# Setup phase: beta/decay gate projection computed channel-major with narrow stationary weights, then transposed back to token-major inside the first head projection

A Trainium2 kernel in raw Bass, reviewed for correctness before it was run.

## The reference

~~~python
import math
import jax, jax.numpy as jnp
from jax import lax
import numpy as np
D_MODEL = 1024
BATCH = 1
SEQ = 512
DEPTH = 1
CHUNK = 64
DN_HEADS = 8
DN_HEAD_DIM = 128
DN_WIDTH = DN_HEADS * DN_HEAD_DIM
CONV_WIDTH = 4
AT_HEADS = 8
AT_HEAD_DIM = 64
AT_WIDTH = AT_HEADS * AT_HEAD_DIM
LEFT_CHUNKS = 8
BAND = LEFT_CHUNKS + 1
REL_CLIP = 256
N_EXPERTS = 64
TOP_K = 6
EXPERT_DIM = 256
SHARED_DIM = 256
ROUTED_SCALE = 2.5
MOE_BLOCK = 128
ALPHA = (2 * DEPTH) ** 0.25
BETA_INIT = (8 * DEPTH) ** -0.25
LN_EPS = 1e-5
RMS_EPS = 1e-6
L2_EPS = 1e-6
NEG_INF = -1e30
_IN_SPLITS = (DN_WIDTH, DN_WIDTH, DN_WIDTH, DN_WIDTH, DN_HEADS, DN_HEADS,
              AT_WIDTH, AT_WIDTH, AT_WIDTH, D_MODEL, D_MODEL)
IN_COLS = sum(_IN_SPLITS)
SPLIT_POINTS = tuple(int(v) for v in np.cumsum(_IN_SPLITS)[:-1])
kernel_name = "hybrid_deltanet_chunkattn_moe_deepnorm"
def layer_norm(x, g, b):
    xf = x.astype(jnp.float32)
    mu = jnp.mean(xf, axis=-1, keepdims=True)
    var = jnp.mean(jnp.square(xf - mu), axis=-1, keepdims=True)
    y = (xf - mu) * lax.rsqrt(var + LN_EPS) * g.astype(jnp.float32) + b.astype(jnp.float32)
    return y.astype(x.dtype)
def causal_depthwise_conv(x, w):
    T = x.shape[1]
    xp = jnp.pad(x, ((0, 0), (CONV_WIDTH - 1, 0), (0, 0)))
    return sum(xp[:, i:i + T] * w[i] for i in range(CONV_WIDTH))
def l2_normalize(x):
    return x * lax.rsqrt(jnp.sum(jnp.square(x), axis=-1, keepdims=True) + L2_EPS)
def delta_rule_chunked(q, k, v, g, beta):
    B, T, H, dk = q.shape
    dv = v.shape[-1]
    nc = T // CHUNK
    def chunks(a):
        return jnp.moveaxis(a.reshape(B, nc, CHUNK, H, -1), 3, 1)
    q, k, v = chunks(q), chunks(k), chunks(v)
    g = jnp.moveaxis(g.reshape(B, nc, CHUNK, H), 3, 1)
    beta = jnp.moveaxis(beta.reshape(B, nc, CHUNK, H), 3, 1)
    gc = jnp.cumsum(g, axis=-1)
    pos = jnp.arange(CHUNK)
    incl = pos[:, None] >= pos[None, :]
    strict = pos[:, None] > pos[None, :]
    decay = jnp.exp(jnp.where(incl, gc[..., :, None] - gc[..., None, :], -jnp.inf))
    kb = k * beta[..., None]
    lower = jnp.where(strict, jnp.einsum('bhnid,bhnjd->bhnij', kb, k) * decay, 0.0)
    eye = jnp.broadcast_to(jnp.eye(CHUNK, dtype=lower.dtype), lower.shape)
    t_inv = lax.linalg.triangular_solve(eye + lower, eye, left_side=True, lower=True,
                                        unit_diagonal=True)
    w = t_inv @ (kb * jnp.exp(gc)[..., None])
    u = t_inv @ (v * beta[..., None])
    qk = jnp.einsum('bhnid,bhnjd->bhnij', q, k) * decay
    q_dec = q * jnp.exp(gc)[..., None]
    k_dec = k * jnp.exp(gc[..., -1:] - gc)[..., None]
    chunk_decay = jnp.exp(gc[..., -1])
    xs = tuple(jnp.moveaxis(a, 2, 0) for a in (u, w, q_dec, qk, k_dec, chunk_decay))
    def step(S, inp):
        u_n, w_n, qd_n, qk_n, kd_n, dec_n = inp
        v_new = u_n - w_n @ S
        o_n = qd_n @ S + qk_n @ v_new
        S = S * dec_n[..., None, None] + jnp.swapaxes(kd_n, -1, -2) @ v_new
        return S, o_n
    S0 = jnp.zeros((B, H, dk, dv), jnp.float32)
    _, o = lax.scan(step, S0, xs)
    return o.transpose(1, 0, 3, 2, 4).reshape(B, T, H, dv)
def gated_deltanet(q_in, k_in, v_in, z, b_in, a_in, conv_w, a_log, dt_bias, norm_w):
    B, T, _ = q_in.shape
    qkv = jax.nn.silu(causal_depthwise_conv(jnp.concatenate([q_in, k_in, v_in], axis=-1), conv_w))
    qkv = qkv.astype(jnp.float32).reshape(B, T, 3, DN_HEADS, DN_HEAD_DIM)
    q = l2_normalize(qkv[:, :, 0]) * (DN_HEAD_DIM ** -0.5)
    k = l2_normalize(qkv[:, :, 1])
    v = qkv[:, :, 2]
    beta = jax.nn.sigmoid(b_in.astype(jnp.float32))
    g = -jnp.exp(a_log.astype(jnp.float32)) * jax.nn.softplus(a_in.astype(jnp.float32)
                                                              + dt_bias.astype(jnp.float32))
    o = delta_rule_chunked(q, k, v, g, beta)
    o = o * lax.rsqrt(jnp.mean(jnp.square(o), axis=-1, keepdims=True) + RMS_EPS)
    o = o * norm_w.astype(jnp.float32) * jax.nn.silu(z.astype(jnp.float32).reshape(o.shape))
    return o.reshape(B, T, DN_WIDTH).astype(q_in.dtype)
def chunk_band_attention(q_in, k_in, v_in, rel_table):
    B, T, _ = q_in.shape
    nc = T // CHUNK
    q = q_in.reshape(B, nc, CHUNK, AT_HEADS, AT_HEAD_DIM)
    pad = ((0, 0), (LEFT_CHUNKS, 0), (0, 0), (0, 0), (0, 0))
    k = jnp.pad(k_in.reshape(B, nc, CHUNK, AT_HEADS, AT_HEAD_DIM), pad)
    v = jnp.pad(v_in.reshape(B, nc, CHUNK, AT_HEADS, AT_HEAD_DIM), pad)
    band_idx = jnp.arange(nc)[:, None] + jnp.arange(BAND)[None, :]
    kb = k[:, band_idx].reshape(B, nc, BAND * CHUNK, AT_HEADS, AT_HEAD_DIM)
    vb = v[:, band_idx].reshape(B, nc, BAND * CHUNK, AT_HEADS, AT_HEAD_DIM)
    scores = jnp.einsum('bnqhd,bnkhd->bhnqk', q, kb).astype(jnp.float32) * (AT_HEAD_DIM ** -0.5)
    q_pos = jnp.arange(CHUNK)
    k_pos = jnp.arange(BAND * CHUNK) - LEFT_CHUNKS * CHUNK
    rel = jnp.clip(k_pos[None, :] - q_pos[:, None], -REL_CLIP, REL_CLIP) + REL_CLIP
    bias = rel_table.astype(jnp.float32)[:, rel]
    key_valid = jnp.repeat(band_idx >= LEFT_CHUNKS, CHUNK, axis=1)
    scores = jnp.where(key_valid[None, None, :, None, :], scores + bias[None, :, None], NEG_INF)
    p = jax.nn.softmax(scores, axis=-1).astype(vb.dtype)
    o = jnp.einsum('bhnqk,bnkhd->bnqhd', p, vb)
    return o.reshape(B, T, AT_WIDTH)
def moe_ffn(x, router_w, router_bias, w_gate_up, w_down, ws_gate_up, ws_down):
    B, T, D = x.shape
    N = B * T
    xt = x.reshape(N, D)
    scores = jax.nn.sigmoid((xt @ router_w).astype(jnp.float32))
    _, sel = lax.top_k(scores + router_bias.astype(jnp.float32), TOP_K)
    wsel = jnp.take_along_axis(scores, sel, axis=-1)
    wsel = wsel / jnp.sum(wsel, axis=-1, keepdims=True) * ROUTED_SCALE
    nk = N * TOP_K
    flat_e = sel.reshape(nk)
    flat_t = jnp.repeat(jnp.arange(N, dtype=jnp.int32), TOP_K)
    flat_w = wsel.reshape(nk)
    order = jnp.argsort(flat_e)
    e_s, t_s, w_s = flat_e[order], flat_t[order], flat_w[order]
    counts = jnp.bincount(flat_e, length=N_EXPERTS)
    start = jnp.cumsum(counts) - counts
    padded = (counts + MOE_BLOCK - 1) // MOE_BLOCK * MOE_BLOCK
    pend = jnp.cumsum(padded)
    pstart = pend - padded
    dest = pstart[e_s] + (jnp.arange(nk) - start[e_s])
    n_blocks = -(-(nk + N_EXPERTS * (MOE_BLOCK - 1)) // MOE_BLOCK)
    n_rows = n_blocks * MOE_BLOCK
    row_tok = jnp.full((n_rows,), N, jnp.int32).at[dest].set(t_s)
    row_w = jnp.zeros((n_rows,), jnp.float32).at[dest].set(w_s)
    blk_e = jnp.minimum(jnp.searchsorted(pend, jnp.arange(n_blocks) * MOE_BLOCK, side='right'),
                        N_EXPERTS - 1)
    x_pad = jnp.concatenate([xt, jnp.zeros((1, D), xt.dtype)], axis=0)
    def block_fn(args):
        tok, wt, e = args
        gu = x_pad[tok] @ w_gate_up[e]
        h = jax.nn.silu(gu[:, :EXPERT_DIM]) * gu[:, EXPERT_DIM:]
        return (h @ w_down[e]) * wt[:, None]
    y_rows = lax.map(block_fn, (row_tok.reshape(n_blocks, MOE_BLOCK),
                                row_w.reshape(n_blocks, MOE_BLOCK), blk_e))
    routed = jax.ops.segment_sum(y_rows.reshape(n_rows, D), row_tok, num_segments=N + 1)[:N]
    gus = xt @ ws_gate_up
    shared = (jax.nn.silu(gus[:, :SHARED_DIM]) * gus[:, SHARED_DIM:]) @ ws_down
    return (routed.astype(x.dtype) + shared).reshape(B, T, D)
def setup_inputs(seed: int = 0) -> dict:
    key = jax.random.key(seed)
    ks = jax.random.split(key, 24)
    L, D = DEPTH, D_MODEL
    nrm = jax.random.normal
    dt = jnp.exp(jax.random.uniform(ks[4], (L, DN_HEADS)) * (math.log(0.1) - math.log(0.001))
                 + math.log(0.001))
    return {
        'x': nrm(ks[0], (BATCH, SEQ, D), jnp.float32),
        'w_in': nrm(ks[1], (L, D, IN_COLS), jnp.float32) * D ** -0.5,
        'conv_w': nrm(ks[2], (L, CONV_WIDTH, 3 * DN_WIDTH), jnp.float32) * CONV_WIDTH ** -0.5,
        'a_log': jnp.log(jax.random.uniform(ks[3], (L, DN_HEADS), jnp.float32, 1.0, 16.0)),
        'dt_bias': dt + jnp.log(-jnp.expm1(-dt)),
        'dn_norm_w': 1.0 + 0.02 * nrm(ks[5], (L, DN_HEAD_DIM), jnp.float32),
        'rel_table': 0.5 * nrm(ks[6], (L, AT_HEADS, 2 * REL_CLIP + 1), jnp.float32),
        'w_branch_a': nrm(ks[7], (L, DN_WIDTH, D), jnp.float32) * DN_WIDTH ** -0.5,
        'w_branch_b': nrm(ks[8], (L, AT_WIDTH, D), jnp.float32) * AT_WIDTH ** -0.5,
        'w_out': nrm(ks[9], (L, D, D), jnp.float32) * D ** -0.5 * BETA_INIT,
        'ln1_g': 1.0 + 0.02 * nrm(ks[10], (L, D), jnp.float32),
        'ln1_b': 0.02 * nrm(ks[11], (L, D), jnp.float32),
        'router_w': nrm(ks[12], (L, D, N_EXPERTS), jnp.float32) * D ** -0.5,
        'router_bias': 0.01 * nrm(ks[13], (L, N_EXPERTS), jnp.float32),
        'expert_w_gate_up': nrm(ks[14], (L, N_EXPERTS, D, 2 * EXPERT_DIM), jnp.float32) * D ** -0.5,
        'expert_w_down': nrm(ks[15], (L, N_EXPERTS, EXPERT_DIM, D), jnp.float32)
                         * EXPERT_DIM ** -0.5 * BETA_INIT,
        'shared_w_gate_up': nrm(ks[16], (L, D, 2 * SHARED_DIM), jnp.float32) * D ** -0.5,
        'shared_w_down': nrm(ks[17], (L, SHARED_DIM, D), jnp.float32) * SHARED_DIM ** -0.5 * BETA_INIT,
        'ln2_g': 1.0 + 0.02 * nrm(ks[18], (L, D), jnp.float32),
        'ln2_b': 0.02 * nrm(ks[19], (L, D), jnp.float32),
    }
def reference(x, w_in, conv_w, a_log, dt_bias, dn_norm_w, rel_table, w_branch_a, w_branch_b,
              w_out, ln1_g, ln1_b, router_w, router_bias, expert_w_gate_up, expert_w_down,
              shared_w_gate_up, shared_w_down, ln2_g, ln2_b):
    for l in range(DEPTH):
        proj = x @ w_in[l]
        dq, dk, dv, dz, db, da, aq, ak, av, ga, gb = jnp.split(proj, SPLIT_POINTS, axis=-1)
        ya = gated_deltanet(dq, dk, dv, dz, db, da, conv_w[l], a_log[l], dt_bias[l],
                            dn_norm_w[l]) @ w_branch_a[l]
        yb = chunk_band_attention(aq, ak, av, rel_table[l]) @ w_branch_b[l]
        mix = (jax.nn.sigmoid(ga) * ya + jax.nn.sigmoid(gb) * yb) @ w_out[l]
        x = layer_norm(ALPHA * x + mix, ln1_g[l], ln1_b[l])
        ffn = moe_ffn(x, router_w[l], router_bias[l], expert_w_gate_up[l], expert_w_down[l],
                      shared_w_gate_up[l], shared_w_down[l])
        x = layer_norm(ALPHA * x + ffn, ln2_g[l], ln2_b[l])
    return x
_drawn_inputs = setup_inputs
def setup_inputs(seed=0):
    import zlib
    import numpy as np
    out = dict(_drawn_inputs(seed))
    spreads = {}
    factors = {'dn_norm_w': 2.776, 'ln2_g': 2.908, 'ln2_b': 2.842}
    for name, (base, spread) in spreads.items():
        noise = np.random.default_rng([zlib.crc32(name.encode()), seed]).standard_normal(out[name].shape)
        drawn = base * np.exp(spread * noise) if base else spread * noise
        out[name] = __import__('jax').numpy.asarray(drawn.astype(out[name].dtype))
    for name, factor in factors.items():
        out[name] = (out[name] * factor).astype(out[name].dtype)
    return out
~~~

## The kernel before

This version passed the check below.

Parts that the change does not touch are left out, as marked.

~~~python
import itertools
from contextlib import ExitStack
import concourse.bass as bass
from concourse import mybir
F32 = mybir.dt.float32
F32R = mybir.dt.float32r
BF16 = mybir.dt.bfloat16
I32 = mybir.dt.int32
ALU = mybir.AluOpType
ACT = mybir.ActivationFunctionType
AX = mybir.AxisListType
P = 128
D = 1024
SEQ = 512
KC = D // P
TT = SEQ // P
HEADS = 8
CONV = 4
LEVELS = 7
HB = P // 2
AHEADS = 8
AD = 64
AW = AHEADS * AD
CLIP = 256
ACHUNK = 64
NE = 64
TOPK = 6
ED = 256
BLK = 64
NBLK = SEQ // BLK
MAXOVER = SEQ * TOPK // BLK
GROUP = 4
LISTS = NE + MAXOVER + GROUP
OOB = float(1 << 20)
SUMS = 2 * SEQ
GU_PARTS = 2
PARTS = 3
ROUTED_SCALE = 2.5
ALPHA = 2.0 ** 0.25
LN_EXP = "natural_log_exp_and_others"
SIGMOID = "sigmoid_and_others"
SILU = "silu_and_others"
GS = 11
LN_EPS = 1e-5
RMS_EPS = 1e-6
L2_EPS = 1e-6
NEG = -1e30
Q0, K0, V0, Z0 = 0, D, 2 * D, 3 * D
BA0 = 4 * D
AQ0 = BA0 + 2 * HEADS
AK0 = AQ0 + AW
AV0 = AK0 + AW
GA0 = AV0 + AW
GB0 = GA0 + D
class Memory:
    def __init__(self, nc, ctx):
        self.nc, self.ctx, self.allocated = nc, ctx, []
    def sb(self, name, shape, dt=F32):
        return self.ctx.enter_context(self.nc.sbuf_tensor(name, shape, dt))
    def sem(self, name):
        self.allocated.append(self.nc.alloc_semaphore(name))
        return self.allocated[-1]
    def sems(self, name, n):
        return [self.sem(f"{name}{i}") for i in range(n)]
def run_phase(nc, phase, *args):
    with ExitStack() as ctx:
        mem = Memory(nc, ctx)
        phase(nc, mem, *args)
        nc.clear_and_free_semaphores(mem.allocated)
        nc.all_engine_barrier()
def setup_phase(nc, mem, T, ps, x, w_in, conv_w, a_log, dt_bias, dn_norm_w):
    zero_done = mem.sem("zero_done")
    const_ready = mem.sem("const_ready")
    pool_step = mem.sem("pool_step")
    x_in = mem.sems("x_in", TT)
    small_in = mem.sem("small_in")
    ba_in = mem.sem("ba_in")
    xT_psum = mem.sems("xT_psum", TT)
    xT_copied = mem.sems("xT_copied", TT)
    ba_psum = mem.sem("ba_psum")
    ba_copied = mem.sem("ba_copied")
    cum_psum = mem.sem("cum_psum")
    gates_act = mem.sem("gates_act")
    gates_dve = mem.sem("gates_dve")
    gates_ready = mem.sem("gates_ready")
    cw_psum = mem.sem("cw_psum")
    cw_ready = mem.sem("cw_ready")
    gc_psum, gc_ready = mem.sem("gc_psum"), mem.sem("gc_ready")
    ident, upper, ones = T["ident"], T["upper"], T["ones"]
    xs, xT, GT = T["x"], T["xT"], T["GT"]
    cw_rows, cw = T["cw_rows"], T["cw"]
    w_ba = T["w_ba"]
    gw = T["gate_work"]
    bias_row = T["bias_row"]
    masks = T["masks"]
    w_head, w_ready, proj_done = T["w_head"], T["w_ready"], T["proj_done"]
    with nc.Block() as block:
        @block.sync
        def _(sp):
            for t in range(TT):
                sp.dma_start(xs[:, t, :], x[0, t * P:(t + 1) * P, :]).then_inc(x_in[t], 16)
            for g, at in enumerate((Q0, K0, V0, Z0)):
                sp.dma_start(w_head[:, g, :, :], w_in[:, at:at + P].rearrange("(c p) n -> p c n", p=P)) \
                    .then_inc(w_ready[g], 16)
        @block.gpsimd
        def _(pool):
            steps = 0
            nc.gpsimd.memset(ones[:, :], 1.0).then_inc(pool_step, 1)
            nc.gpsimd.memset(ident[:, :], 0.0).then_inc(pool_step, 1)
            nc.gpsimd.memset(masks[:, :, :], 0.0).then_inc(pool_step, 1)
            for i, value in enumerate((L2_EPS, RMS_EPS, LN_EPS)):
                nc.gpsimd.memset(T["eps"][:, i:i + 1], value)
            steps = 3
            pool.wait_ge(pool_step, steps)
            nc.gpsimd.affine_select(out=ident[:, :], in_=ident[:, :], compare_op=ALU.not_equal, fill=1.0,
                                    base=0, pattern=[[-1, P]], channel_multiplier=1).then_inc(const_ready, 1)
            nc.gpsimd.affine_select(out=upper[:, :], in_=ones[:, :], compare_op=ALU.is_ge, fill=0.0,
                                    base=0, pattern=[[1, P]], channel_multiplier=-1).then_inc(const_ready, 1)
            for l in range(LEVELS):
                b = 1 << l
                half = masks[:, l, :].rearrange("p (m r) -> p m r", r=2 * b)[:, :, b:2 * b]
                pool.wait_ge(pool_step, steps)
                nc.gpsimd.memset(half, 1.0).then_inc(pool_step, 1)
                pool.wait_ge(pool_step, steps + 1)
                nc.gpsimd.affine_select(out=half, in_=half, compare_op=ALU.is_ge, fill=0.0, base=0,
                                        pattern=[[-2 * b, P // (2 * b)], [0, b]],
                                        channel_multiplier=1).then_inc(pool_step, 1)
                pool.wait_ge(pool_step, steps + 2)
                nc.gpsimd.affine_select(out=half, in_=half, compare_op=ALU.is_ge, fill=0.0, base=b - 1,
                                        pattern=[[2 * b, P // (2 * b)], [0, b]],
                                        channel_multiplier=-1).then_inc(pool_step, 1)
                steps += 3
        @block.tensor
        def _(pe):
            def turn_x(t):
                pe.wait_ge(x_in[t], 16)
                if t >= 2:
                    pe.wait_ge(xT_copied[t - 2], 2)
                for half in range(2):
                    for c in range(KC // 2):
                        at = half * KC // 2 + c
                        mm = nc.tensor.transpose(ps[2 * (t % 2) + half][:, c * P:(c + 1) * P], xs[:, t, at * P:(at + 1) * P],
                                                 ident[:, :])
                    mm.then_inc(xT_psum[t], 1)
            def products_ba(t):
                pe.wait_ge(xT_copied[t], 2)
                for c in range(KC):
                    mm = nc.tensor.matmul(ps[4][:, t * 16:t * 16 + 16], xT[:, c, t * P:(t + 1) * P], w_ba[:, c, :],
                                          start=(c == 0), stop=(c == KC - 1))
                return mm
            pe.wait_ge(const_ready, 2)
            turn_x(0)
            turn_x(1)
            pe.wait_ge(ba_in, 16)
            for t in range(TT):
                mm = products_ba(t)
                if t + 2 < TT:
                    turn_x(t + 2)
            mm.then_inc(ba_psum, 1)
            pe.wait_ge(small_in, 16 * 4)
            nc.tensor.transpose(ps[7][:, 0:96], cw_rows[:, :], ident[0:96, 0:96]).then_inc(cw_psum, 1)
            def projection(g):
                pe.wait_ge(w_ready[g], 16)
                for c in range(KC):
                    mm = nc.tensor.matmul(ps[g][:, :], w_head[:, g, c, :], xT[:, c, :], start=(c == 0), stop=(c == KC - 1))
                mm.then_inc(proj_done[g], 1)
            projection(0)
            pe.wait_ge(gates_ready, 1)
            nc.tensor.matmul(ps[5][:, 0:32], upper[:, :], gw[:, 4, :], start=True, stop=True)
            nc.tensor.matmul(ps[6][:, 0:32], ones[:, :], gw[:, 4, :], start=True, stop=True).then_inc(cum_psum, 1)
            projection(1)
            pe.wait_ge(gates_dve, 7)
            pe.wait_ge(cw_ready, 1)
            nc.tensor.transpose(ps[7][0:HEADS * TT, 0:P], gw[:, 0, :], ident[:, :]).then_inc(gc_psum, 1)
        @block.scalar
        def _(act):
            act.dma_start(w_ba[:, :, :], w_in[:, BA0:AQ0].rearrange("(c p) n -> p c n", p=P)).then_inc(ba_in, 16)
            act.dma_start(cw_rows[:, :], conv_w.rearrange("i (g c) -> (i g) c", c=P)).then_inc(small_in, 16)
            act.dma_start(bias_row[:, 0:HEADS], dt_bias[0:1, :].partition_broadcast(P)).then_inc(small_in, 16)
            act.dma_start(bias_row[:, HEADS:2 * HEADS], a_log[0:1, :].partition_broadcast(P)).then_inc(small_in, 16)
            act.dma_start(T["dn_w"][:, :], dn_norm_w.rearrange("a p -> p a")).then_inc(small_in, 16)
            for t in range(TT):
                act.wait_ge(xT_psum[t], 1)
                nc.scalar.copy(xT[:, 0:KC // 2, t * P:(t + 1) * P],
                               ps[2 * (t % 2)][:, :].rearrange("p (c n) -> p c n", n=P)).then_inc(xT_copied[t], 1)
            b_in = T["ba"][:, :].rearrange("p (t n) -> p n t", n=16)[:, 0:HEADS, :]
            act.wait_ge(ba_copied, 1)
            act.wait_ge(small_in, 16 * 4)
            nc.scalar.activation(gw[:, 0, :].rearrange("p (h t) -> p h t", t=TT), b_in, ACT.Exp,
                                 scale=-1.0).then_inc(gates_act, 1)
            nc.scalar.activation(bias_row[:, 2 * HEADS:3 * HEADS], bias_row[:, HEADS:2 * HEADS],
                                 ACT.Exp).then_inc(gates_act, 1)
            act.wait_ge(gates_dve, 2)
            nc.scalar.activation(gw[:, 3, :], gw[:, 2, :], ACT.Exp, scale=-1.0).then_inc(gates_act, 1)
            act.wait_ge(gates_dve, 3)
            nc.scalar.activation(gw[:, 5, :], gw[:, 3, :], ACT.Ln).then_inc(gates_act, 1)
            act.wait_ge(gates_dve, 8)
            nc.scalar.activation(GT[:, :, 2, :], gw[:, 0, :].rearrange("p (h t) -> p h t", t=TT), ACT.Exp).then_inc(gates_act, 1)
            nc.scalar.activation(GT[:, :, 4, :], gw[:, 5, :].rearrange("p (h t) -> p h t", t=TT),
                                 ACT.Exp).then_inc(gates_act, 1)
            nc.scalar.activation(GT[:, :, 3, :], gw[:, 1, :].rearrange("p (h t) -> p h t", t=TT), ACT.Exp).then_inc(gates_act, 1)
        @block.vector
        def _(dve):
            for t in range(TT):
                dve.wait_ge(xT_psum[t], 2)
                nc.vector.tensor_copy(xT[:, KC // 2:KC, t * P:(t + 1) * P],
                                      ps[2 * (t % 2) + 1][:, :].rearrange("p (c n) -> p c n", n=P)).then_inc(xT_copied[t], 1)
            dve.wait_ge(cw_psum, 1)
            nc.vector.tensor_copy(cw[:, :], ps[7][:, 0:96]).then_inc(cw_ready, 1)
            dve.wait_ge(ba_psum, 1)
            nc.vector.tensor_copy(T["ba"][:, :], ps[4][:, 0:64]).then_inc(ba_copied, 1)
            dve.wait_ge(ba_copied, 1)
            dve.wait_ge(small_in, 16 * 4)
            a_in = T["ba"][:, :].rearrange("p (t n) -> p n t", n=16)[:, HEADS:2 * HEADS, :]
            v = lambda k: gw[:, k, :].rearrange("p (h t) -> p h t", t=TT)
            row = lambda k: bias_row[:, k * HEADS:(k + 1) * HEADS].unsqueeze(2).broadcast_to([P, HEADS, TT])
            nc.vector.tensor_tensor(v(1), a_in, row(0), ALU.add).then_inc(gates_dve, 1)
            dve.wait_ge(gates_dve, 1)
            nc.vector.scalar_tensor_tensor(out=gw[:, 2, :], in0=gw[:, 1, :], scalar=-1.0, in1=gw[:, 1, :],
                                           op0=ALU.mult, op1=ALU.max).then_inc(gates_dve, 1)
            dve.wait_ge(gates_act, 3)
            nc.vector.tensor_scalar(gw[:, 3, :], gw[:, 3, :], 1.0, None, ALU.add).then_inc(gates_dve, 1)
            dve.wait_ge(gates_act, 4)
            nc.vector.scalar_tensor_tensor(out=gw[:, 2, :], in0=gw[:, 1, :], scalar=0.0, in1=gw[:, 5, :],
                                           op0=ALU.max, op1=ALU.add).then_inc(gates_dve, 1)
            dve.wait_ge(gates_dve, 4)
            nc.vector.scalar_tensor_tensor(out=v(4), in0=v(2), scalar=-1.0, in1=row(2),
                                           op0=ALU.mult, op1=ALU.mult).then_inc(gates_ready, 1)
            nc.vector.tensor_scalar(gw[:, 0, :], gw[:, 0, :], 1.0, None, ALU.add).then_inc(gates_dve, 1)
            dve.wait_ge(gates_dve, 5)
            nc.vector.reciprocal(GT[:, :, 1, :], v(0)).then_inc(gates_dve, 1)
            dve.wait_ge(gates_ready, 1)
            nc.vector.tensor_copy(GT[:, :, 5, :], v(4)).then_inc(gates_ready, 1)
            dve.wait_ge(cum_psum, 1)
            dve.wait_ge(gates_dve, 6)
            nc.vector.tensor_copy(gw[:, 0, :], ps[5][:, 0:32]).then_inc(gates_dve, 1)
            dve.wait_ge(gates_dve, 7)
            nc.vector.tensor_copy(GT[:, :, 0, :], v(0)).then_inc(gates_ready, 1)
            nc.vector.tensor_copy(gw[:, 5, :], ps[6][:, 0:32]).then_inc(gates_ready, 1)
            dve.wait_ge(gates_ready, 4)
            nc.vector.tensor_tensor(gw[:, 1, :], gw[:, 5, :], gw[:, 0, :], ALU.subtract).then_inc(gates_dve, 1)
            dve.wait_ge(gc_psum, 1)
            nc.vector.tensor_copy(T["gcT"][:, :], ps[7][0:HEADS * TT, 0:P]).then_inc(gc_ready, 1)
def delta_phase(nc, mem, T, ps, w_in, rel_table, rel_scratch, gc_rows, sums):
    S = mem.sem
    w_ready, proj_done = T["w_ready"], T["proj_done"]
    tap_done = [mem.sems(f"tap{g}_", CONV) for g in range(3)]
    silu_done = mem.sems("silu_done", 4)
    tok_psum = mem.sems("tok_psum", 3)
    kk_psum, kq_psum = S("kk_psum"), S("kq_psum")
    gc_out, gcr_in = S("gc_out"), S("gcr_in")
    gcn_ready, d_ready, dd_exp, dd_ready, egr_ready = S("gcn_ready"), S("d_ready"), S("dd_exp"), S("dd_ready"), S("egr_ready")
    blocks_ready = S("blocks_ready")
    hc_ready = S("hc_ready")
    cwh_ready = S("cwh_ready")
    ssq_ready, qsq_ready = S("ssq_ready"), S("qsq_ready")
    lnk_ready, root_ready = S("lnk_ready"), S("root_ready")
    coef = mem.sems("coef", 4)
    ddc_ready = S("ddc_ready")
    k_scaled, q_scaled, v_scaled = S("k_scaled"), S("q_scaled"), S("v_scaled")
    qterm_ready = S("qterm_ready")
    lt_ready, qk_ready = S("lt_ready"), S("qk_ready")
    loff_ready = mem.sems("loff_ready", LEVELS - 1)
    xt_ready = mem.sems("xt_ready", LEVELS)
    x_psum = S("x_psum")
    x_ready = mem.sems("x_ready", LEVELS - 1)
    y_psum = mem.sems("y_psum", LEVELS)
    y_ready = mem.sems("y_ready", LEVELS)
    z_psum = mem.sems("z_psum", LEVELS - 1)
    zt_psum = mem.sems("zt_psum", LEVELS)
    wt_psum = S("wt_psum")
    wt_ready = S("wt_ready")
    v_psum = mem.sems("v_psum", TT)
    v_ready = mem.sems("v_ready", TT)
    s_psum = mem.sems("s_psum", TT)
    s_ready = mem.sems("s_ready", TT)
    o_psum = S("o_psum")
    osq_ready = S("osq_ready")
    osum_ready = S("osum_ready")
    lno_ready = S("lno_ready")
    ro_ready = S("ro_ready")
    o_ready = S("o_ready")
    ot_psum = S("ot_psum")
    dn_done = S("dn_done")
    av_in, aq_in = S("av_in"), mem.sems("aq_in", 2)
    av_psum, av_ready = mem.sems("av_psum", TT), mem.sems("av_ready", TT)
    aq_psum = mem.sems("aq_psum", 2)
    rel_in, rel_built, rel_out, bias_in = S("rel_in"), S("rel_built"), S("rel_out"), S("bias_in")
    ident, upper, masks = T["ident"], T["upper"], T["masks"]
    xT, GT, cw, dnT, eps = T["xT"], T["GT"], T["cw"], T["dnT"], T["eps"]
    w_head = T["w_head"]
    ch = mem.sb("by_channel", [P, 3, SEQ])
    zs = mem.sb("z_silu", [P, SEQ])
    hc = mem.sb("head_gates", [P, 6, TT])
    cwh = mem.sb("head_taps", [P, CONV * 3])
    gcr = mem.sb("decay_row", [P, SEQ])
    egr = mem.sb("decay_row_exp", [P, SEQ])
    gcn = mem.sb("next_decay", [P, TT])
    dd = mem.sb("decay", [P, TT, P])
    ddc = mem.sb("decay_scaled", [P, TT, P])
    ssq = mem.sb("ssq", [P, 2 * TT])
    lnk = mem.sb("lnk", [P, TT])
    root = mem.sb("root", [P, TT])
    co = mem.sb("coef", [P, 4, TT])
    qterm = mem.sb("qterm", [P, TT])
    kbe = mem.sb("kbe", [P, TT, P])
    kd = mem.sb("kd", [P, TT, P])
    vb = mem.sb("vb", [P, TT, P])
    qdT = mem.sb("qdT", [P, TT, P])
    LTd = mem.sb("LT_diagonal", [P, TT, HB])
    LTo = mem.sb("LT_corner", [HB, TT, HB])
    QK = mem.sb("QK", [P, TT, P])
    LO = mem.sb("LO", [P, LEVELS - 1, TT, HB])
    X = mem.sb("X", [P, TT, HB])
    XT = mem.sb("XT", [P, TT, HB])
    Y = mem.sb("Y", [P, TT, HB])
    XF = mem.sb("XT_whole", [P, TT, P])
    unit = mem.sb("unit_blocks", [P, HB])
    level = mem.sb("level_blocks", [P, LEVELS - 1, HB])
    wTn = mem.sb("wTn", [P, TT, P])
    vn = mem.sb("vn", [P, TT, P])
    St = mem.sb("state", [P, 2, P])
    on = mem.sb("on", [P, TT, P])
    sq = mem.sb("sq_scratch", [P, 3, TT, P])
    osq = mem.sb("osq", [P, 4, TT])
    EXT = SEQ + P
    w_av = mem.sb("w_av", [P, KC, AW])
    w_pair = T["aoT"][:, :, :].rearrange("p j (b n) -> p (j b) n", n=P)
    tab = mem.sb("rel_tab", [AHEADS, 2 * CLIP + 1])
    ext = mem.sb("rel_ext", [AHEADS, EXT])
    bias, av, qkT = T["bias"], T["av"], T["qkT"]
    zero, zero_ready, zeroed = mem.sb("zero_rows", [P, D // 2]), S("zero_ready"), S("zeroed")
    tiles = lambda bank: bank[:, :].rearrange("p (n i) -> p n i", n=TT)
    halves = [slice(0, HB), slice(HB, P)]
    packed = lambda bank, part=slice(0, P): bank[part, 0:TT * HB].rearrange("p (n i) -> p n i", n=TT)
    per_tile = lambda col: col.unsqueeze(2).broadcast_to([P, TT, P])
    all_tiles = lambda m: m.unsqueeze(1).broadcast_to([P, TT, P])
    all_packed = lambda m: m.unsqueeze(1).broadcast_to([P, TT, HB])
    cols = [Q0, K0, V0, Z0]
    rows = gc_rows.rearrange("(h t) p -> h (t p)", t=TT)
    with nc.Block() as block:
        @block.sync
        def _(sp):
            def load(g, m):
                sp.dma_start(w_head[:, g, :, :], w_in[:, bass.ds(cols[g] + m * P, P)].rearrange(
                    "(c p) n -> p c n", p=P)).then_inc(w_ready[g], 16)
            def load_decays(m):
                sp.dma_start(gcr[:, :], rows[bass.ds(m, 1), :].partition_broadcast(P)).then_inc(gcr_in, 16)
            sp.dma_start(gc_rows[:, :], T["gcT"][:, :]).then_inc(gc_out, 16)
            sp.dma_start(tab[:, :], rel_table).then_inc(rel_in, 16)
            sp.wait_ge(gc_out, 16)
            load_decays(0)
            for g in range(4):
                sp.wait_ge(proj_done[g], 1)
                load(g, 1)
            sp.wait_ge(d_ready, 1)
# ... lines 357 to 387 left out
        def _(pe):
            def projection(g, c, head1, bank):
                if c == 0:
                    pe.wait_ge(w_ready[g], 16 * head1)
                mm = nc.tensor.matmul(bank[:, :], w_head[:, g, c, :], xT[:, c, :],
                                      start=(c == 0), stop=(c == KC - 1))
                if c == KC - 1:
# ... lines 395 to 398 left out
            def attention_product(g, c):
# ... lines 400 to 409 left out
                if g < TT:
                    mm = nc.tensor.matmul(ps[g % 2][:, :], xT[:, c, g * P:(g + 1) * P], w_av[:, c, :],
                                          start=(c == 0), stop=(c == KC - 1))
                else:
                    mm = nc.tensor.matmul(ps[g % 2][:, :], w_pair[:, (g - TT) * KC + c, :], xT[:, c, :],
                                          start=(c == 0), stop=(c == KC - 1))
                if c == KC - 1:
# ... lines 417 to 423 left out
            def body(h, fillers):
# ... lines 425 to 444 left out
                for n in range(TT):
                    mm = nc.tensor.transpose(ps[3][:, n * P:(n + 1) * P], ch[:, 1, n * P:(n + 1) * P], ident[:, :])
                mm.then_inc(tok_psum[1], 1)
                for n in range(TT):
# ... lines 449 to 456 left out
                for g, bank in ((0, 2), (2, 4)):
                    pe.wait_ge(silu_done[g], now)
                    for n in range(TT):
                        mm = nc.tensor.transpose(ps[bank][:, n * P:(n + 1) * P], ch[:, g, n * P:(n + 1) * P], ident[:, :])
                    mm.then_inc(tok_psum[g], 1)
                fill(8)
                pe.wait_ge(blocks_ready, 5)
                pe.wait_ge(xt_ready[0], now)
                block_products(ps[6], lambda part, n: XT[part, n, :], lambda part, n: ident[part, part]).then_inc(x_psum, 1)
                fill(1)
                for l in range(1, LEVELS - 1):
# ... lines 468 to 525 left out
                for n in range(TT):
                    mm = nc.tensor.transpose(ps[6][:, n * P:(n + 1) * P], on[:, n, :], ident[:, :])
                mm.then_inc(ot_psum, 1)
                fill(len(queue))
# ... lines 530 to 535 left out
        def _(pool):
            for part in halves:
                nc.gpsimd.tensor_copy(unit[part, :], ident[part, part]).then_inc(blocks_ready, 1)
                nc.gpsimd.tensor_copy(level[part, :, :], masks[part, 0:LEVELS - 1, part]).then_inc(blocks_ready, 1)
            nc.gpsimd.memset(XF[halves[1], :, 0:HB], 0.0).then_inc(blocks_ready, 1)
# ... lines 541 to 638 left out
        def _(dve):
# ... lines 640 to 673 left out
            def body(h, last):
# ... lines 675 to 757 left out
                dve.wait_ge(silu_done[3], now)
                nc.vector.scalar_tensor_tensor(out=dnT[:, h, :], in0=ps[6][:, :], scalar=T["dn_w"][:, 0:1], in1=zs[:, :],
                                               op0=ALU.mult, op1=ALU.mult).then_inc(dn_done, 1)
            with dve.Fori(0, HEADS - 1) as h:
                body(h, False)
            body(HEADS - 1, True)
def attention_phase(nc, mem, T, ps, w_in, w_a):
    S = mem.sem
# ... lines 766 to 779 left out
    PAIRS = AHEADS // 2
    ident, xT, aoT = T["ident"], T["xT"], T["aoT"]
    w_pair = mem.sb("w_pair", [P, 2, KC, P])
    w_pair1, pair1_in = T["w_pair1"], T["pair1_in"]
    av, bias = T["av"], T["bias"]
    qk = [T["qkT"], mem.sb("attn_qk_odd", [P, 2, SEQ])]
    START = [0, P, 3 * P, 6 * P]
    PACKED = 10 * P
    sc = mem.sb("scores", [P, 2, 2, PACKED])
    small = mem.sb("softmax_small", [P, 2, 3, 2 * TT])
    PT = mem.sb("weightsT", [P, 2, 2, SEQ])
    cols = [AQ0, AK0]
    ORDER = (3, 2, 1, 0)
# ... lines 793 to 795 left out
    with nc.Block() as block:
# ... lines 797 to 808 left out
        def _(pool):
            both = ((xT, T["xh"], T["xl"]), (T["dnT"], T["dnh"], T["dnl"]))
            step = KC // PAIRS
            for g in range(2):
# ... lines 813 to 823 left out
        def _(pe):
            def projection(j, g, c):
# ... lines 826 to 831 left out
                w = w_pair1 if j == 1 else w_pair
                mm = nc.tensor.matmul(ps[g][:, :], w[:, g, c, :], xT[:, c, :], start=(c == 0), stop=(c == KC - 1))
                if c == KC - 1:
                    mm.then_inc(pair_psum[g], 1)
# ... lines 836 to 846 left out
            def transposes(j, kt):
                for e in range(2):
# ... lines 849 to 852 left out
                    for n in range(kt, TT):
                        mm = nc.tensor.transpose(ps[4 + e][:, n * P:(n + 1) * P], rows_of(j, e, n)[:, kt * P:(kt + 1) * P],
                                                 ident[:, :])
                    mm.then_inc(pt_psum[e], 1)
            def values(j, kt):
# ... lines 858 to 940 left out
        def _(dve):
            def biased(j, n):
                L = (n + 1) * P
# ... lines 944 to 975 left out
def mix_phase(nc, mem, T, ps, w_in, w_a, w_b, w_out, ln_g, ln_b, x1_rows, router_w, router_bias, ws_gu):
# ... lines 977 to 998 left out
    idx_ready, first_col = mem.sem("idx_ready"), mem.sems("first_col", GROUP)
    xs, xT, dnT, aoT, ident, upper, eps = (T[n] for n in ("x", "xT", "dnT", "aoT", "ident", "upper", "eps"))
    w_t, aoh, aol = T["w_t"], T["aoh"], T["aol"]
    sg = T["av"][:, :, :].rearrange("p (q k) n -> p q k n", q=2)
    w_hi, w_lo = T["w_hi"], T["w_lo"]
    mT = dnT
    wo_low, wo_high = (at(f"w_out_{n}", [P, KC // 2, D], n) for n in ("dnl", "bias"))
    wo = lambda c: (wo_low if c < KC // 2 else wo_high)[:, c % (KC // 2), :]
# ... lines 1007 to 1013 left out
    M = M[:, :].rearrange("p (t e) -> p t e", t=TT)
    wr, score, biased, iota_e = (at(n, s, "qkT", o) for n, s, o in (
        ("wr", [P, KC, NE], 0), ("score", [P, TT, NE], 2048), ("biased", [P, 2, NE], 3072), ("iota_e", [P, P], 3584)))
    stats, mv, brow, top, topi, topf, place, tok, wk, wsum = (at(n, s, "end", o, dt) for n, s, o, dt in (
# ... lines 1018 to 1020 left out
        ("wsum", [P, 2, TT], 1056, F32)))
    work, count, where, at_k, dup = (at(n, s, "dnT", o) for n, s, o in (
        ("work", [P, TOPK, TT, NE], 0), ("count", [P, 4, NE], 6144), ("where", [P, TT, NE], 7168),
        ("at_k", [P, 4, TOPK, TT], 8192), ("dup", [P, 2, 2, BLK], 8576)))
# ... lines 1025 to 1028 left out
    HALF = D // 2
    TURNS = KC // 2
    ROUND = 1.5 * 2.0 ** 23
    EACH = TOPK // PARTS
# ... lines 1033 to 1036 left out
    with nc.Block() as block:
# ... lines 1038 to 1083 left out
        def _(pe):
# ... lines 1085 to 1105 left out
            def turn_x1(t):
                pe.wait_ge(ln_done[t], 1)
                columns = xs[:, t, :].rearrange("p (q c) -> p c q", c=KC)
                for half in range(2):
                    for c in range(KC // 2):
                        mm = nc.tensor.transpose(ps[2 * t + half][:, tile(c)], columns[:, half * KC // 2 + c, :], ident[:, :])
                    mm.then_inc(x1t_psum[t], 1)
            def logits(t):
                pe.wait_ge(x1t_ready[t], 2)
                for c in range(KC):
                    mm = nc.tensor.matmul(ps[2 * t][:, 0:NE], xT[:, c, tile(t)], wr[:, c, :], start=(c == 0), stop=(c == KC - 1))
                mm.then_inc(lg_psum[t], 1)
            def shared_steps():
                for lo, hi in ((0, P), (P, 3 * P), (3 * P, SEQ)):
                    for g in range(4):
                        for c in range(KC):
                            mm = nc.tensor.matmul(shared_bank[g][:, lo:hi], wg[:, c, tile(g)], xT[:, c, lo:hi],
                                                  start=(c == 0), stop=(c == KC - 1))
                            if hi == SEQ and c == KC - 1:
# ... lines 1125 to 1177 left out
            for v in range(2):
                mm = nc.tensor.transpose(ps[4 + 2 * v][:, 0:P], dup[:, v, :, :].rearrange("p a s -> p (a s)"), ident[:, :])
            mm.then_inc(slot_psum, 1)
            fill(96)
        @block.scalar
        def _(act):
# ... lines 1184 to 1194 left out
            def copy_x1(t, half):
                act.wait_ge(x1t_psum[t], half + 1)
                nc.scalar.copy(xT[:, half * KC // 2:(half + 1) * KC // 2, tile(t)],
                               ps[2 * t + half][:, :].rearrange("p (c n) -> p c n", n=P)).then_inc(x1t_ready[t], 1)
            def body(i, first=False, last=False):
# ... lines 1200 to 1239 left out
        def _(pool):
# ... lines 1241 to 1247 left out
            for h in range(4):
                of_h = spread[:, 16 * h:16 * h + 16].rearrange("p (l r) -> p l r", r=4)
                for r0, r1, first in ((h, 4, 0), (0, h, 16 * (4 - h))):
                    if r0 < r1:
                        nc.gpsimd.iota(of_h[:, :, r0:r1], pattern=[[1, 4], [16, r1 - r0]], base=4 * h + first,
                                       channel_multiplier=0, allow_small_or_imprecise_dtypes=True).then_inc(gs, 1)
            nc.gpsimd.tensor_tensor(strict[:, :], upper[:, :], ident[:, :], ALU.subtract).then_inc(gs, 1)
            nc.gpsimd.memset(ones[:, :], 1.0).then_inc(gs, 1)
            last_token = pool.to_reg(SEQ - 1)
# ... lines 1257 to 1267 left out
        def _(dve):
# ... lines 1269 to 1345 left out
            dve.wait_ge(x1t_psum[TT - 1], 2)
            nc.vector.tensor_copy(xT[:, KC // 2:KC, tile(TT - 1)],
                                  ps[2 * TT - 1][:, :].rearrange("p (c n) -> p c n", n=P)).then_inc(x1t_ready[TT - 1], 1)
            choose(TT - 1)
# ... lines 1350 to 1407 left out
def experts_phase(nc, mem, T, ps, x1_rows, sums, w_down, ln_g, ln_b, out):
    STEPS = 2 * GROUP
    PAIRS = STEPS // 2
    TURNS = NE // STEPS
    SHARED_TURN = TURNS // 2
# ... lines 1413 to 1441 left out
    st_done, ag_done, ln_ln, ln_rs, ln_m, ln_done, out_done = (
        mem.sems(n, TT) for n in ("fst", "fag", "fll", "frs", "flm", "fld", "out_done"))
    ident, wgu, wdn = T["ident"], T["wgu"], T["wdn"]
    tok_idx, tok_over, row_idx, slot_w, over_from = (T[n] for n in ("tok_idx", "tok_over", "row_idx", "slot_w", "over_from"))
    xg, col = T["xg"], T["col"]
# ... lines 1447 to 1457 left out
    HALF = D // 2
    xs, eps = T["x"], T["eps"]
    shared = ps[5]
    even_sums = xg
    odd_sums = T["xT"][:, :, :].rearrange("p (t a) n -> p t (a n)", t=TT)
    blank_word = at("blank_word", [P, 3], "qkT", 1632)
    g_row, b_row = at("ln2_g_row", [P, D], "w_t"), at("ln2_b_row", [P, D], "w_t", 4096)
# ... lines 1465 to 1472 left out
    with nc.Block() as block:
# ... lines 1474 to 1584 left out
        def _(pe):
            def transposes(i, q, a, first=False):
# ... lines 1587 to 1590 left out
                for c in range(KC // 2):
                    chunk = a * KC // 2 + c
                    mm = nc.tensor.transpose(ps[2 + a][:, c * P:(c + 1) * P], xg[:, q, chunk * P:(chunk + 1) * P], ident[:, :])
                mm.then_inc(xt_psum[2 * q + a], 1)
            def gate_up_products(bank, x, k, part):
# ... lines 1596 to 1607 left out
            def over_transposes(bank):
                nc.tensor.matmul(bank[:, 0:BLK], xo[:, 0:P], ident[0:BLK, 0:BLK], start=True, stop=True)
                for c in range(1, KC):
                    mm = nc.tensor.transpose(bank[:, c * BLK:(c + 1) * BLK], xo[:, c * P:(c + 1) * P], ident[0:BLK, 0:BLK])
                mm.then_inc(over_xt_psum, 1)
            def later(i, s, last=False):
# ... lines 1614 to 1617 left out
                with pe.If(start < end):
                    with pe.Fori(start, end) as j:
# ... lines 1620 to 1625 left out
                        pe.wait_ge(over_h, j + 1)
                        nc.tensor.transpose(shared[:, 0:P], h_o[:, :], ident[:, :]).then_inc(over_h_psum, 1)
                        pe.wait_ge(dn_in[k], 16 * now)
                        pe.wait_ge(over_ht, j + 1)
# ... lines 1630 to 1641 left out
            def hidden(i, s, first=False):
                k, now = block_at(i, s)
                pe.wait_ge(h_ready[k], now)
                nc.tensor.transpose(ps[4][:, k % 2 * P:k % 2 * P + P], h[:, k % 2, :], ident[:, :]).then_inc(h_psum[k], 1)
            def down(i, s, first=False):
                k, now = block_at(i, s)
# ... lines 1648 to 1800 left out
def program(nc, x, w_in, conv_w, a_log, dt_bias, dn_norm_w, rel_table, w_branch_a, w_branch_b, w_out, ln1_g, ln1_b,
            router_w, router_bias, expert_w_gate_up, expert_w_down, shared_w_gate_up, shared_w_down, ln2_g, ln2_b,
            out):
    with ExitStack() as ctx:
        mem = Memory(nc, ctx)
        ps = [ctx.enter_context(nc.psum_tensor(f"bank{i}", [P, 512], F32)) for i in range(8)]
        T = {
            "ident": mem.sb("ident", [P, P]),
            "upper": mem.sb("upper", [P, P]),
            "ones": mem.sb("ones", [P, P]),
            "eps": mem.sb("eps", [P, 3]),
            "x": mem.sb("x_rows", [P, TT, D]),
            "xT": mem.sb("xT", [P, KC, SEQ]),
        }
        front_start = nc.sbuf_base
        branches = ctx.enter_context(ExitStack())
        front = Memory(nc, branches)
        T |= {
# ... lines 1819 to 1821 left out
            "bias_row": front.sb("bias_row", [P, 3 * HEADS]),
            "w_ba": front.sb("w_ba", [P, KC, 2 * HEADS]),
            "ba": front.sb("ba", [P, TT * 2 * HEADS]),
            "cw_rows": front.sb("cw_rows", [CONV * 3 * HEADS, P]),
            "cw": front.sb("cw", [P, CONV * 3 * HEADS]),
# ... lines 1827 to 1829 left out
        region_dnT = nc.sbuf_base
        T["dnT"] = front.sb("dnT", [P, HEADS, SEQ])
        region_aoT = nc.sbuf_base
        T["aoT"] = front.sb("aoT", [P, AHEADS // 2, SEQ])
        w_in, conv_w, rel_table = w_in[0], conv_w[0], rel_table[0]
        rel_scratch = nc.dram_tensor("rel_scratch", [AHEADS, SEQ + P], F32, kind="Internal").ap()
        gc_rows = nc.dram_tensor("gc_rows", [HEADS * TT, P], F32, kind="Internal").ap()
        x1_rows = nc.dram_tensor("x1_rows", [SEQ, D], F32, kind="Internal").ap()
        sums = [nc.dram_tensor(f"sum_rows{n}", [SUMS, D // 2], F32, kind="Internal").ap() for n in range(2)]
# ... lines 1839 to 1862 left out
        run_phase(nc, attention_phase, T, ps, w_in, w_branch_a[0])
        region = {"front": front_start, "dnT": region_dnT, "aoT": region_aoT, "av": region_av, "qkT": region_qkT,
                  "bias": region_bias, "w_t": after_splits}
        T["w_t"] = split.sb("w_tile", [P, 4 * KC, P])
# ... lines 1867 to 1877 left out
        T["shared_hT"] = at("shared_hT", [P, ED // P, SEQ], "bias", 12288)
        T["xg"] = at("gathered_x", [P, GROUP, D], "dnT")
        T["over_from"], T["tok_idx"], T["tok_over"], T["row_idx"], T["slot_w"], T["col"] = (
            at(n, s, "end", o, dt) for n, s, o, dt in (
# ... lines 1882 to 1902 left out
_INS = ["x", "w_in", "conv_w", "a_log", "dt_bias", "dn_norm_w", "rel_table", "w_branch_a", "w_branch_b", "w_out",
        "ln1_g", "ln1_b", "router_w", "router_bias", "expert_w_gate_up", "expert_w_down", "shared_w_gate_up",
        "shared_w_down", "ln2_g", "ln2_b"]
_OUTS = [((1, SEQ, D), "float32")]
def kernel(**inputs):
# ... lines 1908 to 1913 left out
    for name in _INS:
        a = _np.ascontiguousarray(inputs[name])
        arrays[f"in_{name}_dram"] = a
        args.append(nc.dram_tensor(f"in_{name}_dram", a.shape, _mybir.dt.from_np(a.dtype), kind="ExternalInput").ap())
    for i, (shape, dtype) in enumerate(_OUTS):
        dt = _mybir.dt.from_np(_np.dtype(dtype))
        args.append(nc.dram_tensor(f"out_{i}_dram", shape, dt, kind="ExternalOutput").ap())
# ... lines 1921 to 1925 left out
~~~

## The change

The 16 gate columns (`w_ba`) become the stationary operand and the transposed input `xT` streams past them. Each product then loads 16 weight columns instead of 128. The result is channel-major, `[16, 512]` in bank 4. The vector engine copies it into a borrowed corner of `dnT`, and four small transposes return it to the token-major layout that the gate arithmetic expects. The transposes sit after the second product of `projection(0)`, so that the tensor engine has work while the copy runs.

~~~diff
--- before.py
+++ after.py
@@ -76,8 +76,9 @@
     small_in = mem.sem("small_in")
     ba_in = mem.sem("ba_in")
     xT_psum = mem.sems("xT_psum", TT)
     xT_copied = mem.sems("xT_copied", TT)
+    baT_psum, baT_ready = mem.sem("baT_psum"), mem.sem("baT_ready")
     ba_psum = mem.sem("ba_psum")
     ba_copied = mem.sem("ba_copied")
     cum_psum = mem.sem("cum_psum")
     gates_act = mem.sem("gates_act")
@@ -90,8 +91,9 @@
     xs, xT, GT = T["x"], T["xT"], T["GT"]
     cw_rows, cw = T["cw_rows"], T["cw"]
     w_ba = T["w_ba"]
     gw = T["gate_work"]
+    baT = T["dnT"][0:16, 0, :]
     bias_row = T["bias_row"]
     masks = T["masks"]
     w_head, w_ready, proj_done = T["w_head"], T["w_ready"], T["proj_done"]
     with nc.Block() as block:
@@ -144,9 +146,9 @@
                     mm.then_inc(xT_psum[t], 1)
             def products_ba(t):
                 pe.wait_ge(xT_copied[t], 2)
                 for c in range(KC):
-                    mm = nc.tensor.matmul(ps[4][:, t * 16:t * 16 + 16], xT[:, c, t * P:(t + 1) * P], w_ba[:, c, :],
+                    mm = nc.tensor.matmul(ps[4][0:16, t * P:(t + 1) * P], w_ba[:, c, :], xT[:, c, t * P:(t + 1) * P],
                                           start=(c == 0), stop=(c == KC - 1))
                 return mm
             pe.wait_ge(const_ready, 2)
             turn_x(0)
@@ -155,15 +157,21 @@
             for t in range(TT):
                 mm = products_ba(t)
                 if t + 2 < TT:
                     turn_x(t + 2)
-            mm.then_inc(ba_psum, 1)
+            mm.then_inc(baT_psum, 1)
             pe.wait_ge(small_in, 16 * 4)
             nc.tensor.transpose(ps[7][:, 0:96], cw_rows[:, :], ident[0:96, 0:96]).then_inc(cw_psum, 1)
             def projection(g):
                 pe.wait_ge(w_ready[g], 16)
                 for c in range(KC):
                     mm = nc.tensor.matmul(ps[g][:, :], w_head[:, g, c, :], xT[:, c, :], start=(c == 0), stop=(c == KC - 1))
+                    if g == 0 and c == 1:
+                        pe.wait_ge(baT_ready, 1)
+                        for t in range(TT):
+                            back = nc.tensor.transpose(ps[7][:, P + t * 16:P + t * 16 + 16], baT[:, t * P:(t + 1) * P],
+                                                       ident[0:16, 0:16])
+                        back.then_inc(ba_psum, 1)
                 mm.then_inc(proj_done[g], 1)
             projection(0)
             pe.wait_ge(gates_ready, 1)
             nc.tensor.matmul(ps[5][:, 0:32], upper[:, :], gw[:, 4, :], start=True, stop=True)
@@ -204,12 +212,14 @@
             for t in range(TT):
                 dve.wait_ge(xT_psum[t], 2)
                 nc.vector.tensor_copy(xT[:, KC // 2:KC, t * P:(t + 1) * P],
                                       ps[2 * (t % 2) + 1][:, :].rearrange("p (c n) -> p c n", n=P)).then_inc(xT_copied[t], 1)
+            dve.wait_ge(baT_psum, 1)
+            nc.vector.tensor_copy(baT, ps[4][0:16, :]).then_inc(baT_ready, 1)
             dve.wait_ge(cw_psum, 1)
             nc.vector.tensor_copy(cw[:, :], ps[7][:, 0:96]).then_inc(cw_ready, 1)
             dve.wait_ge(ba_psum, 1)
-            nc.vector.tensor_copy(T["ba"][:, :], ps[4][:, 0:64]).then_inc(ba_copied, 1)
+            nc.vector.tensor_copy(T["ba"][:, :], ps[7][:, P:P + 64]).then_inc(ba_copied, 1)
             dve.wait_ge(ba_copied, 1)
             dve.wait_ge(small_in, 16 * 4)
             a_in = T["ba"][:, :].rearrange("p (t n) -> p n t", n=16)[:, HEADS:2 * HEADS, :]
             v = lambda k: gw[:, k, :].rearrange("p (h t) -> p h t", t=TT)
~~~

## The check

The check is the build for the chip, then a run in the instruction-level simulator with its race detector on. The run must end, and the outputs must be finite and agree with the reference within bounds. The ways it can end:

A. it passes
B. a data race: two accesses to the same memory (SBUF, PSUM or DRAM) that nothing orders, a PSUM bank conflict among them
C. a semaphore race: a wait that different increments can meet, or an increment or clear that is not ordered with a wait and can change what the wait sees
D. deadlock or hang: instructions wait on each other for ever, whether the build finds the cycle, the simulator stops, or the run times out
E. NaN or inf turns up in an output or on the way
F. wrong values: finite, but they differ from the reference by more than the check allows
G. a read of memory that was never written or still holds another tile's data, or an access out of bounds
H. the build refuses the kernel: no space, an operand or instruction that the hardware rules do not allow, or a check of the builder such as low-precision accumulation
I. the chip stops the program with an error

## The review, before the run

**Shapes and layout.** `w_ba[:, c, :]` is [128, 16] and `xT[:, c, t*P:(t+1)*P]` is [128, 128], so the output is [16, 128]. This matches `ps[4][0:16, t * P:(t + 1) * P]`. Four tiles fill 512 fp32 columns, exactly one bank.

The return transposes take [16, 128] with a 16x16 identity and give [128, 16] at column `P + t*16`. Copying `ps[7][:, P:P + 64]` into `T["ba"]` restores the old `(t n)` order, so `a_in` and `b_in` are unchanged. Everything is fp32, and only rounding can differ.

**Accumulation bits.** The four groups in bank 4 run one after another. Each closes before the next `start`, so clearing the bank's bits harms none. The transposes interrupt the open group in `ps[0]`, but they write bank 7, so bank 0 keeps its bits. Safe.

**`baT` in `dnT[0:16, 0, :]`.** Nothing else in the setup phase touches `dnT`. The delta phase starts after `nc.all_engine_barrier()`. The DVE write reaches the PE reads through `baT_ready`. All 16x512 elements are written before they are read.

**Bank 4.** `mm.then_inc(baT_psum, 1)` sits on the last product of t=3. DVE waits for it, and PE does not write bank 4 again in this phase. Safe.

**Banks 0 to 3.** `products_ba(3)` and the earlier waits on `xT_copied[t] >= 2` cover the copies out before `projection(0)` writes `ps[0]`. Unchanged.

**Counts and deadlock.** `baT_psum`, `baT_ready` and `ba_psum` each get one increment and one wait for 1. The PE order is products, cw transpose, two projection products, wait `baT_ready`. DVE can reach the `baT` copy without anything PE does later. No cycle.

**Bank 7, the doubtful place.** Two uses now share this bank. PE writes `ps[7][:, 0:96]` and signals `cw_psum`. DVE then reads it with `nc.vector.tensor_copy(cw[:, :], ps[7][:, 0:96])`. The new transposes write `ps[7][:, 128:192]` on all 128 partitions, so they touch the same bank and all the same quadrants.

The DVE order is: copy `baT`, increment `baT_ready`, wait `cw_psum`, copy `cw`. The signal that releases the PE transposes therefore comes before the DVE read of bank 7. PE waits only for `pe.wait_ge(baT_ready, 1)`. Its `pe.wait_ge(cw_ready, 1)` still stands much later, ahead of the `gcT` transpose. No chain of semaphores runs from the `cw` copy to the `back` transposes.

The columns are disjoint, but that does not help. The Trainium skill's PSUM page says that a tensor write and a vector read in one bank and quadrant collide at different addresses too, and asks for semaphores by bank.

Timing makes an overlap less likely without excluding it. After the products, PE still issues two 512-column fp32 matmuls. DVE needs roughly 0.66 µs for the 512-column copy and about 0.23 µs for the 96-column one. The distance rests on queue timing and on when `w_ready[0]` arrives. A detector that follows ordering by semaphores sees an unordered pair. A detector that compares bytes only, or actual overlap in time, would let it pass.

The old version kept these apart: gates in bank 4, cw in bank 7, and an explicit `cw_ready` wait before bank 7 was written again. Waiting for `cw_ready` before the four transposes, or sending them to bank 4 after `baT_ready`, would close the gap.

**Later reuse of bank 7.** The `gcT` transpose waits for `gates_dve >= 7`. DVE reaches that value only after its own wait on `ba_copied`, so the `ba` read is ordered before it. Safe.

**Least trust:** the new writes to `ps[7]`, released by `baT_ready` and not by `cw_ready`.

Chances: A 36, B 55, C 1, D 2, E 1, F 2, G 1, H 1, I 1.

Forecast: B.

## The result

The version failed with a data race.

~~~text
PsumBankConflict: PSUM bank conflict (core 0): PE WRITE(bank7) and the earlier DVE READ(bank7) both use PSUM bank 7, partitions 0-31, and nothing orders them: the earlier instruction is DVE instruction #6 and engine PE is only synchronized with DVE instructions through #5. Two engines may not access one 2048-byte PSUM bank within the same 32-partition quadrant at the same time, reads included and whether or not their bytes overlap (here partitions 0-127 on DVE and 0-127 on PE): the bank is one single-ported RAM per partition and the hardware does not arbitrate. On trn2 the NEFF runs to completion and NRT reports TRAINIUM_NC_ERROR_TYPE_PSUM_COLLISION (NRT_EXEC_COMPLETED_WITH_ERR, code 1004), a colliding read can return corrupted data and a colliding Activation or DVE write is mostly dropped; measured for every pairing of a PE write, an Activation read or write and a DVE read or write in one block, clean across quadrants and across banks. Order the two with a semaphore wait, or put them on different banks. (neuron-cc's scheduler fences such pairs, in a pass concourse does not run; Tile serializes the accesses to each PSUM bank.)
Prior Instruction I-265 : DVE TensorCopy wait:S[cw_psum]>=1 out=[dt.float32@cw_set:[[96, 128], [1, 96]]] in=[dt.float32@bank7_set:[[512, 128], [1, 96]]]  update:S[cw_ready]++1
Current Instruction I-200 :  PE Matmult wait:S[baT_ready]>=1 out=[dt.float32@bank7_set+128:[[512, 128], [1, 16]]] in=[dt.float32@ident_set:[[128, 16], [1, 16]], dt.float32@dnT_set:[[4096, 16], [1, 128]]] start_tensor_calc=True stop_tensor_calc=True is_transpose=True tile_size=(32, 128) tile_position=(0, 0) 
~~~

## The repair

A later version passed the same check. Against the failing version:

~~~diff
--- before.py
+++ after.py
@@ -162,19 +162,19 @@
             pe.wait_ge(small_in, 16 * 4)
             nc.tensor.transpose(ps[7][:, 0:96], cw_rows[:, :], ident[0:96, 0:96]).then_inc(cw_psum, 1)
             def projection(g):
                 pe.wait_ge(w_ready[g], 16)
                 for c in range(KC):
                     mm = nc.tensor.matmul(ps[g][:, :], w_head[:, g, c, :], xT[:, c, :], start=(c == 0), stop=(c == KC - 1))
                     if g == 0 and c == 1:
                         pe.wait_ge(baT_ready, 1)
                         for t in range(TT):
-                            back = nc.tensor.transpose(ps[7][:, P + t * 16:P + t * 16 + 16], baT[:, t * P:(t + 1) * P],
+                            back = nc.tensor.transpose(ps[6][:, t * 16:t * 16 + 16], baT[:, t * P:(t + 1) * P],
                                                        ident[0:16, 0:16])
                         back.then_inc(ba_psum, 1)
                 mm.then_inc(proj_done[g], 1)
             projection(0)
             pe.wait_ge(gates_ready, 1)
             nc.tensor.matmul(ps[5][:, 0:32], upper[:, :], gw[:, 4, :], start=True, stop=True)
             nc.tensor.matmul(ps[6][:, 0:32], ones[:, :], gw[:, 4, :], start=True, stop=True).then_inc(cum_psum, 1)
             projection(1)
             pe.wait_ge(gates_dve, 7)
@@ -212,19 +212,19 @@
             for t in range(TT):
                 dve.wait_ge(xT_psum[t], 2)
                 nc.vector.tensor_copy(xT[:, KC // 2:KC, t * P:(t + 1) * P],
                                       ps[2 * (t % 2) + 1][:, :].rearrange("p (c n) -> p c n", n=P)).then_inc(xT_copied[t], 1)
             dve.wait_ge(baT_psum, 1)
             nc.vector.tensor_copy(baT, ps[4][0:16, :]).then_inc(baT_ready, 1)
             dve.wait_ge(cw_psum, 1)
             nc.vector.tensor_copy(cw[:, :], ps[7][:, 0:96]).then_inc(cw_ready, 1)
             dve.wait_ge(ba_psum, 1)
-            nc.vector.tensor_copy(T["ba"][:, :], ps[7][:, P:P + 64]).then_inc(ba_copied, 1)
+            nc.vector.tensor_copy(T["ba"][:, :], ps[6][:, 0:64]).then_inc(ba_copied, 1)
             dve.wait_ge(ba_copied, 1)
             dve.wait_ge(small_in, 16 * 4)
             a_in = T["ba"][:, :].rearrange("p (t n) -> p n t", n=16)[:, HEADS:2 * HEADS, :]
             v = lambda k: gw[:, k, :].rearrange("p (h t) -> p h t", t=TT)
             row = lambda k: bias_row[:, k * HEADS:(k + 1) * HEADS].unsqueeze(2).broadcast_to([P, HEADS, TT])
             nc.vector.tensor_tensor(v(1), a_in, row(0), ALU.add).then_inc(gates_dve, 1)
             dve.wait_ge(gates_dve, 1)
             nc.vector.scalar_tensor_tensor(out=gw[:, 2, :], in0=gw[:, 1, :], scalar=-1.0, in1=gw[:, 1, :],
                                            op0=ALU.mult, op1=ALU.max).then_inc(gates_dve, 1)
~~~

## Which parts matter

Each of these was run through the same check:

- only the part of the repair at lines 171 to 171 (from `back = nc.tensor.transpose(ps[7][:, P + t * 16:P + t * 16 + 16], baT[:`) of the failing version: read memory that it had not written, or went out of bounds ("RuntimeError: Attempt to read data for psum tensor bank7 (id: 8) accessed memory that's uninitialized")
- only the part of the repair at lines 221 to 221 (from `nc.vector.tensor_copy(T["ba"][:, :], ps[7][:, P:P + 64]).then_inc(ba_c`) of the failing version: failed with a data race, as before

## Why

**Fault.** The change sends the four return transposes to bank 7: `back = nc.tensor.transpose(ps[7][:, P + t * 16:P + t * 16 + 16], baT[:, t * P:(t + 1) * P],`. That bank already holds the transposed conv taps, which DVE reads with `nc.vector.tensor_copy(cw[:, :], ps[7][:, 0:96]).then_inc(cw_ready, 1)`. The columns are disjoint, 0 to 95 against 128 to 191. Both accesses cover all 128 partitions, so they share bank 7 in every quadrant.

**Why nothing orders them.** Before the transposes PE waits for `baT_ready`. DVE raises it with the copy of `baT`, which stands in front of the `cw` copy in the vector block.

Counting DVE copies in code order gives four `xT` copies, then the `baT` copy as the fifth and the `cw` copy as the sixth. This fits the message: the earlier instruction is "DVE instruction #6" and PE "is only synchronized with DVE instructions through #5". The sixth raises `cw_ready`, and PE waits for that after `projection(1)`, just before the `gcT` transpose. The next DVE signal that PE waits for, `gates_ready`, also stands behind the transposes.

The printed PE instruction has output `bank7_set+128`, which is P + 0 * 16. It is therefore the transpose of trip t = 0, the first access to bank 7 behind the new wait.

The message calls the DVE read the earlier one. The race is a missing order; the message does not show that the two overlapped in simulated time.

**Repair.** Line 171 of the failing version, with the transposes moved to `ps[6]`, is what removes the race. The runs of parts support this:

- With line 221 alone, the transposes still write bank 7 and the run fails with the same race.
- With line 171 alone, no race was reported. DVE then reads `ps[7][:, P:P + 64]`, columns 128 to 191, which no instruction of the setup phase now writes. The `cw` transpose fills columns 0 to 95, and the `gcT` transpose writes columns 0 to 127 later. The run fails with the uninitialised read of bank7.

Line 221 is thus the companion that points the reader at the new place. Both lines are needed to pass, but only the first removes the conflict.

**Cure or silence.** It is a cure, because the two accesses now use different banks. Bank 6 is free at that point. `turn_x` uses banks 0 to 3, the gate products use bank 4, and the only other write to `ps[6]` in this phase is the `ones` product. PE issues that product after `pe.wait_ge(gates_ready, 1)`. DVE first raises `gates_ready` after its own `dve.wait_ge(ba_copied, 1)`, so the `ba` copy out of bank 6 has finished before the bank is written again.

**What need not change.** The swapped operands of `products_ba`, the borrowed `dnT` space, the semaphores `baT_psum` and `baT_ready`, and the transposes inside the open accumulation group of `ps[0]` all stay in the version that passes.

**Not settled.** Two other repairs look sufficient by the code, both not run: waiting for `cw_ready` before the transposes, or writing them to bank 4 and moving their reader there too; the last access to bank 4 before them is the `baT` copy itself.

## On a chip

Yes, if the two accesses meet in time: the Trainium skill's PSUM page says the hardware does not arbitrate a TensorE write against a VectorE read in one bank and quadrant, even at disjoint columns, and that the run ends with status 1004 and the read mostly returns wrong data. Here that could corrupt the conv taps in `cw`. Whether they meet on a given run depends on timing that nothing above measured.

## The review in hindsight

The review named the cause and the right letter. The deciding step was to list the DVE order and see that "The signal that releases the PE transposes therefore comes before the DVE read of bank 7", then to note that `cw_ready` is waited for only later and that disjoint columns do not help.

A weak remark is "Timing makes an overlap less likely without excluding it." It gives times for the DVE copies but none for PE's two products, so the two sides are not compared. If PE reaches `pe.wait_ge(baT_ready, 1)` before the `baT` copy ends, and `cw_psum` is already up, the end of that one copy releases both the transposes and the `cw` copy, so the two can start close together.

The 36 given to A rested on a doubt about the detector. The missing order was already complete from the code, and the message says that the rule holds "whether or not their bytes overlap".

## What to carry to other kernels

When a change puts a new result into spare columns of a PSUM bank, list every other engine's access to that bank and find the semaphore that orders each one; disjoint columns give no protection. A wait does not cover what an engine issues after the instruction that raises the semaphore, so check that the other engine's access to the bank is not among those. When a result moves to another bank, move its reader in the same edit.
